# Two-layer trunk: retention/neighbourhood attention, bidirectional SSD, and convolutional gated FFNs

A Trainium2 kernel in Tile, and a series of changes to it. Each change is traced through the code, then its result is given.

The kernel keeps 512 tokens of width 1024 in `E.x` and runs token mixers and gated FFNs on them. Projections split each fp32 operand into a high and a low float32r part, and `mm3` accumulates three matmuls of those parts in PSUM. `mixer1` is a bidirectional state-space mixer over four chunks of 128 tokens: `steps` makes step sizes and prefix sums of log decays, `head` builds the weights inside a chunk, `state` and `inter` carry states between chunks, and `pair` multiplies the weights by the values. In `head` the SP queue broadcasts rows of `pd` into `pb`, ScalarE forms exponents and exponentials, and VectorE selects and multiplies. Tile derives the semaphores and slot waits from the tile accesses, and `E.together` adds explicit edges from the matmuls in `pair` to the multiplies that finish their weights.

## The inputs

The reference program's inputs, by name, type and shape:

~~~text
x: float32 [1, 512, 1024]
norm_mix_pre: float32 [2, 1024]
norm_mix_post: float32 [2, 1024]
norm_ffn_pre: float32 [2, 1024]
norm_ffn_post: float32 [2, 1024]
ab_w_in: float32 [1, 1024, 3584]
ab_ret_decay_logit: float32 [1, 2, 8]
ab_ret_gn_g: float32 [1, 512]
ab_na_rpb: float32 [1, 8, 15, 31]
ab_w_out: float32 [1, 1024, 1024]
c_w_in: float32 [1, 1024, 5184]
c_conv_w: float32 [1, 5, 3072]
c_conv_b: float32 [1, 3072]
c_dt_bias: float32 [1, 2, 32]
c_a_log: float32 [1, 2, 32]
c_d_skip: float32 [1, 32]
c_norm_g: float32 [1, 2048]
c_w_out: float32 [1, 2048, 1024]
ffn_w_up: float32 [2, 1024, 5632]
ffn_conv_w: float32 [2, 3, 5632]
ffn_conv_b: float32 [2, 5632]
ffn_w_down: float32 [2, 2816, 1024]
~~~

## The kernel

This version passes the check below. Parts that the changes do not touch are left out, as marked.

~~~python
from contextlib import ExitStack
import concourse.bass as bass
import concourse.tile as tile
from concourse import mybir
from concourse.masks import make_identity
F32 = mybir.dt.float32
R32 = mybir.dt.float32r
BF16 = mybir.dt.bfloat16
U32 = mybir.dt.uint32
AF = mybir.ActivationFunctionType
ALU = mybir.AluOpType
PSUM = bass.MemoryType.PSUM
DRAM = bass.MemoryType.DRAM
P = 128
S = 512
NT = S // P
D = 1024
KD = D // P
EPS = 1e-6
FFN = 2816
NF = FFN // P
class Env:
    def __init__(self, ctx, tc):
        self.tc, self.nc = tc, tc.nc
        nc = self.nc
        pool = lambda name, bufs, **kw: ctx.enter_context(tc.tile_pool(name=name, bufs=bufs, **kw))
# ... lines 27 to 34 left out
        pool("pad", 1).tile([P, 32], F32, name="pad")
# ... lines 36 to 38 left out
        head = self.const.tile([P, 96 + P], F32, name="head")
# ... lines 40 to 42 left out
        self.x = self.res.tile([P, NT, D], F32, name="x")
        self.xh = self.res.tile([P, KD, S], R32, name="xh")
        self.xl = self.res.tile([P, KD, S], R32, name="xl")
        self.late, self.xs = [], {}
    def wunit(self, src, parts=None):
        nc = self.nc
        st = self.wst.tile([P, 1024], F32, name="wst")
        nc.sync.dma_start(st, src)
        halves = slice(0, 512), slice(512, 1024)
        if parts is None:
            hi, lo = self.whi.tile([P, 1024], R32, name="whi"), self.wlo.tile([P, 1024], R32, name="wlo")
# ... lines 54 to 56 left out
        with self.tc.high_priority(60):
            for j, c in enumerate(halves):
                self.split(parts[j], parts[j + 2], st[:, c])
        return [(parts[j], parts[j + 2]) for j in range(2)]
    def bcast(self, row):
        g = self.gain.tile([P, D], F32, name="gain")
        self.nc.sync.dma_start(g, row.partition_broadcast(P))
        return g
    def split(self, hi, lo, src):
        self.nc.scalar.copy(hi, src)
        self.nc.vector.tensor_tensor(lo, src, hi.bitcast(F32), op=ALU.subtract)
    def mm3(self, out, lh, ll, rh, rl, first, last):
        mm = self.nc.tensor.matmul
        mm(out, lh, rh, start=first, stop=False)
        mm(out, ll, rh, start=False, stop=False)
        mm(out, lh, rl, start=False, stop=last)
    def together(self, products, inputs):
        for m in products:
            for i in inputs:
                self.tc.add_manual_dep(m.ins, i.ins.name, mybir.DependencyInfo(
                    mybir.DependencyClass.Sync, mybir.DependencyReason.DATA))
    def proj_fm(self, out, w, c0=0, c1=S):
        for k in range(KD):
            hi, lo = w[k // 4]
            c = slice(k % 4 * P, k % 4 * P + P)
            self.mm3(out[:, c0:c1], hi[:, c], lo[:, c],
                     self.xh[:, k, c0:c1], self.xl[:, k, c0:c1], k == 0, k == KD - 1)
    def inv_rms(self, name, a, b=None):
        nc = self.nc
        v = self.small.tile([P, 1], F32, name="v_" + name)
        nc.vector.tensor_scalar(v, a, EPS, b, op0=ALU.add, **({"op1": ALU.add} if b is not None else {}))
        r = self.small.tile([P, 1], F32, name="r_" + name)
        nc.gpsimd.tensor_tensor(r, v, self.mhalf, op=ALU.pow)
        return r
    def sumsq(self, src, n, name):
        s = self.small.tile([P, 1], F32, name=name)
        w = src.shape[-1]
        junk = self.tmp.tile([P, w], BF16, name="junk", tag="tmp")
        self.nc.scalar.activation(junk, src, AF.Square, scale=float(n) ** -0.5, accum_out=s)
        return s
    def norm(self, t, g_pre):
        nc = self.nc
        ss = self.sumsq(self.x[:, t, :], D, "ssx")
        r = self.inv_rms("x", ss)
        self.xs[t] = []
        for h in range(2):
            c = slice(h * 512, (h + 1) * 512)
            xs = self.tmp.tile([P, 512], F32, name="xs", tag="tmp")
            nc.vector.scalar_tensor_tensor(xs, self.x[:, t, c], r, g_pre[:, c], op0=ALU.mult, op1=ALU.mult)
            self.xs[t].append(xs)
    def turn(self, t):
        nc = self.nc
        for h, xs in enumerate(self.xs[t]):
            pt = self.px.tile([P, 4, P], F32, name="pt", tag="px")
            for j in range(4):
                nc.tensor.transpose(pt[:, j], xs[:, j * P:(j + 1) * P], self.ident)
            o = (slice(None), slice(h * 4, h * 4 + 4), slice(t * P, (t + 1) * P))
            self.split(self.xh[o], self.xl[o], pt)
    def post_half(self, st, t, n, ps, g_post, eng=None, m=None):
        nc = self.nc
        s = self.sumsq(ps, D, f"ssm{n}")
        if m is None:
            m = self.tmp.tile([P, 512], F32, name="mg", tag="tmp")
        (eng or nc.vector).tensor_tensor(m, ps, g_post[:, n * 512:(n + 1) * 512], op=ALU.mult)
        st.setdefault(t, []).append((s, m))
    def finish(self, steps, st, done):
        for step in steps.split():
            t = int(step[1])
            if step[0] == "x":
                self.post_norm(st, t)
            elif step[0] == "s":
                done(t)
            elif t in self.xs:
                self.turn(t)
    def flush(self):
        if self.late:
            self.late.pop(0)()
    def post_norm(self, st, t):
        nc = self.nc
        (s0, m0), (s1, m1) = st[t]
        r = self.inv_rms("m", s0, s1)
        for h, m in enumerate((m0, m1)):
            xs = self.x[:, t, h * 512:(h + 1) * 512]
            nc.vector.scalar_tensor_tensor(xs, m, r, xs, op0=ALU.mult, op1=ALU.add)
DOWN = ("x0 s0", "x1 s1 t0", "x2 s2 t1", "x3 s3")
LATE = ("t2", "t3")
def down_tm(E, batches, w_dram, act, g_post, done, extra):
# ... lines 144 to 146 left out
    for b, parts in enumerate(batches):
# ... lines 148 to 152 left out
        for t in range(NT):
            tt = slice(t * P, (t + 1) * P)
            for n, k1, w in ws:
                if k1 == 0:
                    late = len(ps) >= NT and last and len(parts) > 1 and t == 0
                    ps[n, t] = (E.px if late else E.mm).tile([P, 512], F32, name="mm", tag="px" if late else "mm")
# ... lines 159 to 166 left out
def ffn(E, w_up, cw, w_down, g_post_row, done):
    nc, tc = E.nc, E.tc
    with ExitStack() as ctx:
        hp = ctx.enter_context(tc.tile_pool(name="ffn_h", bufs=NF))
        cp = ctx.enter_context(tc.tile_pool(name="ffn_c", bufs=1))
        cwt = cp.tile([P, 2, NF, 4], F32, name="cwt")
        nc.sync.dma_start(cwt, cw)
        hs = []
        def conv(ps, s, f):
            w = lambda i: cwt[:, s, f, i:i + 1]
            o = E.tmp.tile([P, S], F32, name=f"cv{s}", tag="tmp")
            nc.scalar.activation(o, ps, AF.Identity, scale=w(1), bias=w(3))
            nc.vector.scalar_tensor_tensor(o[:, 1:], ps[:, :S - 1], w(0), o[:, 1:], op0=ALU.mult, op1=ALU.add)
            nc.vector.scalar_tensor_tensor(o[:, :S - 1], ps[:, 1:], w(2), o[:, :S - 1], op0=ALU.mult, op1=ALU.add)
            return o
        def tail(f, pg, pv):
            g = conv(pg, 0, f)
            nc.scalar.activation(g, g, AF.Gelu_apprx_tanh)
            v = conv(pv, 1, f)
            nc.vector.tensor_tensor(v, g, v, op=ALU.mult)
            h = (hp.tile([P, S], R32, name="hh"), hp.tile([P, S], R32, name="hl"))
            E.split(*h, v)
            hs.append(h)
        extra = lambda i=0: [hp.tile([P, S], R32, name=n) for n in ("hh", "hh", "hl", "hl")]
        w0 = [[E.wunit(w_up[s, f], extra() if 2 * f + s >= 2 else None) for s in range(2)] for f in range(2)]
        p0 = [[E.mm.tile([P, S], F32, name="mm") for s in range(2)] for f in range(2)]
# ... lines 193 to 200 left out
        for f in range(2, NF):
            ps = []
            for s in range(2):
                w = E.wunit(w_up[s, f])
                ps.append(E.mm.tile([P, S], F32, name="mm"))
# ... lines 206 to 225 left out
NPAIR = 4
TOEP = S + 3 * P
NA_PAIRS = ((0, 1), (2, 3), (1, 2), (3, 4), (5, 6), (4, 5), (6, 7))
NA_BLK = ((0, 0, 1), (1, 2, 3), (3, 3, 4), (4, 5, 6))
NA_KIND = (0, 1, 1, 2)
OUT_ORDER = (1, 0, 6, 4, 5, 2, 3, 7)
PAIRS = (
# ... lines 233 to 237 left out
def mixer0(E, w0, w_v, w_fm, tabs, dist_d, logit, gn, bias, w_out, g_post_row, done):
    nc, tc = E.nc, E.tc
    with ExitStack() as ctx:
        pool = lambda name, bufs: ctx.enter_context(tc.tile_pool(name=name, bufs=bufs))
        one, two, sd, bp = pool("m0", 1), pool("m0b", 2), pool("m0s", 7), pool("m0n", 2)
        rot = one.tile([P, 2, S], F32, name="rot")
        nc.sync.dma_start(rot, tabs)
        dist = one.tile([P, TOEP], F32, name="dist")
        nc.sync.dma_start(dist, dist_d)
        bones = one.tile([P, P], F32, name="bones")
# ... lines 248 to 250 left out
        zg = one.tile([P, 48], F32, name="zg")
# ... lines 252 to 254 left out
        lp = log1p_exp_neg(E, lambda n: one.tile([P, 16], F32, name="lp_" + n), z)
        lg = one.tile([P, 2, 8], F32, name="lg")
# ... lines 257 to 259 left out
        rv = one.tile([P, NT, 512], F32, name="rv")
        nvd = E.dram.tile([8, 64, 512], F32, name="nvd")
        for s in range(2):
            ps = [E.mm.tile([P, 512], F32, name="mm") for _ in range(NT)]
# ... lines 264 to 270 left out
            for t in range(NT):
                if s == 0:
                    pv = ps[t].rearrange("p (h d) -> p h d", h=8)
                    mu = E.small.tile([P, 8], F32, name="mu")
# ... lines 275 to 279 left out
                else:
                    nv = E.tmp.tile([P, 512], F32, name="nv", tag="tmp")
# ... lines 282 to 284 left out
        for i, pr in enumerate(NA_PAIRS):
            v = one.tile([P, 512], F32, name=f"nvt{i}")
# ... lines 287 to 289 left out
        cat = [one.tile([P, S], F32, name=f"cat{i}") for i in range(KD)]
        def stack(nm, src):
            ts = []
            for h in range(2):
                t = one.tile([P] + list(src.shape[1:]), R32, name=f"{nm}{h}")
                a, b = slice(h * 64, h * 64 + 64), slice(64 - h * 64, 128 - h * 64)
                nc.scalar.copy(t[a], src[a])
                nc.vector.tensor_tensor(t[b], src[a], t[a].bitcast(F32), op=ALU.subtract)
                ts.append(t)
            return ts
        lows = {}
        zero = E.tmp.tile([P, S], F32, name="zero", tag="tmp")
        nc.gpsimd.memset(zero, 0.0)
        for nm in ("rq", "nk"):
            lows[nm] = [one.tile([P, S], R32, name=f"{nm}l{h}") for h in range(2)]
# ... lines 305 to 307 left out
        def twice(nm, src, scale=1.0):
            ts, ls = [], lows[nm]
            for h in range(2):
                t = one.tile([P, S], R32, name=f"{nm}{h}")
                a, b = slice(h * 64, h * 64 + 64), slice(64 - h * 64, 128 - h * 64)
                nc.scalar.activation(t[a], src[a], AF.Copy, scale=scale)
                nc.vector.scalar_tensor_tensor(ls[h][a], src[a], scale, t[a].bitcast(F32), op0=ALU.mult, op1=ALU.subtract)
                nc.scalar.activation(t[b], src[a], AF.Copy, scale=scale)
                ts.append(t)
            return ts, ls
        def project(p, o, nm):
            i = ("rk", "rq", "rg", "nq", "nk").index(nm)
            w = E.wunit(w_fm[i, p])
            ps = E.mm.tile([P, S], F32, name="mm")
            E.proj_fm(ps, w)
            if i < 2:
                a = E.tmp.tile([P, S], F32, name="ra", tag="tmp")
                b = E.tmp.tile([P, S], F32, name="rb", tag="tmp")
# ... lines 326 to 332 left out
            elif i == 2:
                o[nm] = two.tile([P, S], F32, name=nm)
# ... lines 335 to 339 left out
        def decays(p, o):
            o["toep"] = []
            for h in range(2):
                t = two.tile([P, TOEP], F32, name="toep")
                c = 2 * p + h
                nc.vector.tensor_scalar(t, dist, lg[:, 1, c:c + 1], None, op0=ALU.mult)
                nc.vector.scalar_tensor_tensor(t, dist, lg[:, 0, c:c + 1], t, op0=ALU.mult, op1=ALU.min)
                nc.scalar.activation(t, t, AF.Exp)
                o["toep"].append(t)
        def ret_scores(p, o, i):
            o["sd", i] = []
            for h in range(2):
                ps = E.px.tile([P, S], F32, name="sc", tag="px")
                kt, (qt, ql) = o["rk"][h][:, i * P:(i + 1) * P], o["rq"]
                nc.tensor.matmul(ps, kt, qt[h], start=True, stop=False)
                nc.tensor.matmul(ps, kt, ql[h], start=False, stop=True)
                m = sd.tile([P, S], F32, name="sd", tag="sd")
                w = nc.vector.tensor_tensor(m, ps, o["toep"][h][:, 384 - i * P:384 - i * P + S], op=ALU.mult)
                o["sd", i].append((m, w))
        def ret_values(p, o, i):
            if i == 0:
                o["ry"] = E.px.tile([P, S], F32, name="y", tag="px")
# ... lines 362 to 371 left out
        def ret_norm(p, o):
            y = o["ry"]
            sq = sd.tile([P, S], F32, name="sq", tag="sd")
            nc.scalar.activation(sq, y, AF.Square)
            vp = E.px.tile([P, S], F32, name="var", tag="px")
            nc.tensor.matmul(vp, bones, sq, start=True, stop=True)
            rs = sd.tile([P, S], F32, name="rs", tag="sd")
            nc.vector.tensor_scalar(rs, vp, EPS, None, op0=ALU.add)
            nc.scalar.activation(rs, rs, AF.Sqrt)
            nc.vector.reciprocal(rs, rs)
            nc.gpsimd.tensor_tensor(rs, rs, o["rg"], op=ALU.mult)
            nc.vector.scalar_tensor_tensor(cat[p], y, gnt[:, p:p + 1], rs, op0=ALU.mult, op1=ALU.mult)
        groups = lambda ap: ap.rearrange("p (r g c) -> p g r c", r=8, g=8)
        def nb_softmax(p, o, i):
            h, bb = i // 2, i % 2
            if bb == 0:
                o["bt", h] = bp.tile([P, 3, 256], F32, name="nbias")
                nc.sync.dma_start(o["bt", h], bias[2 * p + h])
            ps = E.px.tile([P, 2, 256], F32, name="sc", tag="px")
            e = sd.tile([P, 2, 256], F32, name="e", tag="sd")
            mx = E.small.tile([P, 2], F32, name="mx")
            sm = E.small.tile([P, 2], F32, name="sm")
            for j in range(2):
# ... lines 395 to 399 left out
                nc.tensor.matmul(pj, qt, groups(kl[h])[:, g0:g0 + 4], start=False, stop=True)
                nc.vector.tensor_tensor_reduce(e[:, j], ps[:, j], o["bt", h][:, NA_KIND[b]], op0=ALU.add, op1=ALU.max,
                                               scale=1.0, scalar=-3e38, accum_out=mx[:, j:j + 1])
            nc.vector.tensor_scalar(mx, mx, -1.0, None, op0=ALU.mult)
            for j in range(2):
                nc.scalar.activation(e[:, j], e[:, j], AF.Exp, bias=mx[:, j:j + 1], accum_out=sm[:, j:j + 1])
            nc.vector.reciprocal(sm, sm)
            for j in range(2):
                nc.vector.tensor_scalar(e[:, j], e[:, j], sm[:, j:j + 1], None, op0=ALU.mult)
            o["e", i] = e
        def nb_weights(p, o, i):
            pt = E.px.tile([P, 2, 2, P], F32, name="pt", tag="px")
            for j in range(2):
                for k in range(2):
                    nc.tensor.transpose(pt[:, j, k], o["e", i][:, j, k * P:(k + 1) * P], E.ident)
            o["w", i] = sd.tile([P, 2, 2, P], F32, name="w", tag="sd")
            (nc.scalar.copy if i % 2 else nc.vector.tensor_copy)(o["w", i], pt)
        def nb_values(p, o):
            y = E.px.tile([P, 4, P], F32, name="y", tag="px")
            for b in range(4):
                for i in range(2):
                    for h in range(2):
                        c = (2 * p + h) * 64
                        nc.tensor.matmul(y[h * 64:h * 64 + 64, b], nvt[NA_BLK[b][1 + i]][:, c:c + 64],
                                         o["w", 2 * h + b // 2][:, b % 2, i], start=i == 0, stop=i == 1)
            nc.scalar.copy(cat[4 + p].rearrange("p (r b c) -> p b r c", r=8, b=4),
                           y.rearrange("p b (r c) -> p b r c", r=8))
# ... lines 427 to 440 left out
        extra = lambda i: [one.tile([P, S], R32, name="x", tag=t) for t in dead[i]] or None
        down_tm(E, ([(0, 2)], [(0, 2), (1, 4)]), w_out, lambda i: (E.xh[:, OUT_ORDER[i]], E.xl[:, OUT_ORDER[i]]), g_post, done, extra)
NG = 4
HPG = 8
SSD_H = NG * HPG
SLOTS = (
# ... lines 447 to 451 left out
TAIL = ("x0 s0", "x1 s1", "x2 s2 t0", "x3 s3 t1")
def mixer1(E, w_dt, w_fm, cw, dtc, cols, mask, w_out, g_post_row, done):
    nc, tc = E.nc, E.tc
    C = P
    H, H2 = SSD_H, 2 * SSD_H
    with ExitStack() as ctx:
        pool = lambda name, bufs: ctx.enter_context(tc.tile_pool(name=name, bufs=bufs))
        one, two, four = pool("m1", 1), pool("m1b", 2), pool("m1d", 4)
        few = pool("m1s", 1)
        few.tile([P, 32], F32, name="pad")
        cwt = few.tile([P, NG, 6, 6], F32, name="cwt")
        nc.sync.dma_start(cwt, cw)
        um = one.tile([P, P], F32, name="um")
        nc.sync.dma_start(um, mask)
        col = few.tile([P, 2, 4 * NG], F32, name="col")
        nc.sync.dma_start(col, cols)
        mean = few.tile([P, 1], F32, name="mean")
        nc.vector.memset(mean, 1.0 / 512)
        xd = E.dram.tile([NT, P, D], F32, name="xd")
        for t in range(NT):
            nc.sync.dma_start(xd[t], E.x[:, t, :])
        tok = one.tile([P, 2, NT, H2], F32, name="tok")
        etot = one.tile([P, H2, NT], F32, name="etot")
        pd = E.dram.tile([H2, S], F32, name="pd")
        yd = E.dram.tile([H2, S], F32, name="yd")
        def steps():
            st = E.wst.tile([P, 512], F32, name="wst")
            nc.sync.dma_start(st, w_dt)
            wh = E.whi.tile([P, 512], R32, name="whi")
            wl = E.wlo.tile([P, 512], R32, name="wlo")
            E.split(wh, wl, st)
            ps = E.mm.tile([P, S], F32, name="mm")
            for k in range(KD):
                c = slice(k * H2, k * H2 + H2)
                E.mm3(ps[:H2], wh[:, c], wl[:, c], E.xh[:, k], E.xl[:, k], k == 0, k == KD - 1)
            bc = few.tile([P, 3], F32, name="bc")
            nc.sync.dma_start(bc, dtc)
            nc.scalar.activation(bc[:, 1:2], bc[:, 1:2], AF.Exp)
            nc.vector.tensor_scalar(bc[:, 1:2], bc[:, 1:2], -1.0, None, op0=ALU.mult)
            half = lambda name: E.tmp.tile([P, 256], F32, name=name, tag="tmp")
            chunks = lambda ap: ap.rearrange("p (c l) -> p c l", c=2)
            z, la, pf, tm = half("z"), half("la"), half("pf"), half("tm")
            for i in range(2):
                nc.scalar.activation(z[i * H2:i * H2 + H2], ps[:H2, i * 256:i * 256 + 256], AF.Identity,
                                     bias=bc[:H2, 0:1])
            with tc.tile_pool(name="lp", bufs=1) as lpp:
                dt = lpp.tile([P, 256], F32, name="dt")
                sw = lpp.tile([P, 256], F32, name="sw")
                ysc = lpp.tile([P, 256], F32, name="ysc")
                msk = half("msk")
                lp = log1p_exp_neg(E, lambda n: lpp.tile([P, 256], F32, name="lp_" + n), z)
                nc.vector.scalar_tensor_tensor(dt, z, 0.0, lp, op0=ALU.max, op1=ALU.add)
                nc.vector.tensor_scalar(la, dt, bc[:, 1:2], None, op0=ALU.mult)
                nc.vector.memset(msk, 1.0)
                nc.vector.memset(chunks(msk)[:, :, 0:1], 0.0)
                nc.vector.tensor_tensor_scan(pf, msk, la, 0.0, op0=ALU.mult, op1=ALU.add)
                ones = lpp.tile([P, P], F32, name="ones")
                diag = lpp.tile([P, 2, P], F32, name="diag")
                tot = lpp.tile([P, 2, 1], F32, name="tot")
                nc.vector.tensor_copy(tot, chunks(pf)[:, :, C - 1:C])
                for i in range(2):
                    r = slice(i * H2 + H, i * H2 + H2)
                    nc.vector.tensor_tensor(pf[r], pf[r], la[r], op=ALU.subtract)
                nc.vector.tensor_tensor(chunks(tm), tot.broadcast_to([P, 2, C]), chunks(pf), op=ALU.subtract)
                et = lpp.tile([P, 2], F32, name="et")
                nc.scalar.activation(et, tot.rearrange("p c o -> p (c o)"), AF.Exp)
                nc.vector.memset(ones, 1.0)
                for c in range(2):
                    nc.vector.tensor_scalar(diag[:, c], E.ident, et[:, c:c + 1], None, op0=ALU.mult)
                pe = E.px.tile([P, 2, P], F32, name="pe", tag="px")
# ... lines 522 to 524 left out
                for i in range(2):
                    r = slice(i * H2, i * H2 + H2)
                    nc.sync.dma_start(pd[:, i * 256:i * 256 + 256], pf[r])
                    f, b = slice(i * H2, i * H2 + H), slice(i * H2 + H, i * H2 + H2)
                    nc.scalar.activation(ysc[f], pf[f], AF.Exp)
                    nc.scalar.activation(ysc[b], tm[b], AF.Exp)
                    nc.scalar.activation(sw[f], tm[f], AF.Exp)
                    nc.scalar.activation(sw[b], pf[b], AF.Exp)
                    nc.sync.dma_start(yd[:, i * 256:i * 256 + 256], ysc[r])
                nc.vector.tensor_tensor(sw, sw, dt, op=ALU.mult)
                ex = lpp.tile([P, 256], F32, name="lp_e")
                nc.vector.tensor_scalar(ex, dt, 1e-20, None, op0=ALU.max)
                nc.scalar.activation(ex, ex, AF.Ln)
                nc.vector.scalar_tensor_tensor(ex, pf, bc[:, 2:3], ex, op0=ALU.mult, op1=ALU.add)
                for i, s in enumerate((ex, sw)):
                    pt = E.px.tile([P, 2, 2, H2], F32, name="pt", tag="px")
                    for c in range(2):
                        nc.tensor.transpose(pt[:, c].rearrange("p i h -> p (i h)"), s[:, c * C:(c + 1) * C], E.ident)
                    nc.scalar.copy(tok[:, i].rearrange("p (i c) h -> p c i h", i=2), pt)
        def rows(i, dr, g, c):
            o = dr * H + g * HPG
            return tok[:, i, c, o:o + HPG].rearrange("p (h o) -> p h o", o=1).broadcast_to([P, HPG, 64])
        hv = lambda ap: ap.rearrange("p (h d) -> p h d", h=HPG)
        def to_tok(src, dst):
            pt = E.px.tile([P, NT, P], F32, name="pt", tag="px")
            for c in range(NT):
                nc.tensor.transpose(pt[:, c], src[:, c * C:(c + 1) * C], E.ident)
            nc.scalar.copy(dst, pt)
        def project(o, i, ps=None):
            g = o["g"]
            if ps is None:
                w = E.wunit(w_fm[g, i])
                ps = E.mm.tile([P, S], F32, name="mm")
                E.proj_fm(ps, w)
            if i >= 6:
                r = four.tile([P, S], F32, name="z")
                o["silu"].append((r, ps, i))
                return
            r = (one if i == 0 else two if i == 1 else four).tile(
                [P, S], F32, name="bf" if i == 0 else "cf" if i == 1 else "xf")
            wc = lambda j: cwt[:, g, i, j:j + 1]
            nc.scalar.activation(r, ps, AF.Identity, scale=wc(2), bias=wc(5))
            for j, d in ((1, 1), (3, -1), (0, 2), (4, -2)):
                a, b = (slice(d, None), slice(0, S - d)) if d > 0 else (slice(0, S + d), slice(-d, None))
                nc.vector.scalar_tensor_tensor(r[:, a], ps[:, b], wc(j), r[:, a], op0=ALU.mult, op1=ALU.add)
            o["silu"].append((r, r, i))
        def silus(o):
# ... lines 572 to 576 left out
            for r, _, i in o["silu"]:
                o["t"][i] = r
                if i == 0:
                    o["bt"] = one.tile([P, NT, P], F32, name="bt")
                    to_tok(r, o["bt"])
                elif 2 <= i < 6:
                    if "x" not in o:
                        o["x"] = two.tile([P, NT, 512], F32, name="xt")
                    to_tok(r, o["x"][:, :, (i - 2) * P:(i - 1) * P])
            o["silu"] = []
        def products(o):
            pg = E.px.tile([P, NT, P], F32, name="pg", tag="px")
            for c in range(NT):
                cc = slice(c * C, (c + 1) * C)
                nc.tensor.matmul(pg[:, c], o["t"][0][:, cc], o["t"][1][:, cc], start=True, stop=True)
            o["gt"] = one.tile([P, NT, P], F32, name="gt")
            nc.scalar.copy(o["gt"], pg)
        def state(o, dr, i):
            g = o["g"]
            c = i if dr == 0 else NT - 1 - i
            xs = E.tmp.tile([P, 512], F32, name="xs", tag="tmp")
            nc.vector.tensor_tensor(hv(xs), hv(o["x"][:, c]), rows(1, dr, g, c), op=ALU.mult)
            ps = E.px.tile([P, 512], F32, name="st", tag="px")
            nc.tensor.matmul(ps, o["bt"][:, c], xs, start=True, stop=True)
            ns = one.tile([P, 512], F32, name=f"state{dr}{i}")
            if i == 0:
                nc.scalar.copy(ns, ps)
            else:
                h = dr * H + g * HPG
                nc.vector.tensor_tensor(hv(ns), hv(o["st"][dr, i - 1]), etot[:, h:h + HPG, c:c + 1].broadcast_to([P, HPG, 64]),
                                        op=ALU.mult)
                nc.vector.tensor_tensor(ns, ps, ns, op=ALU.add)
            o["st"][dr, i] = ns
        def head(o, j):
            g = o["g"]
            h = g * HPG + j
            pb = [three.tile([P, NT, C], F32, name="pb", bufs=5) for _ in range(2)]
            for dr in range(2):
                nc.sync.dma_start(pb[dr], pd[dr * H + h].partition_broadcast(P))
            for dr in range(2):
                for c in range(NT):
                    nc.scalar.activation(pb[dr][:, c], pb[dr][:, c], AF.Identity, scale=1.0 - 2 * dr,
                                         bias=tok[:, 0, c, dr * H + h:dr * H + h + 1])
            nc.vector.copy_predicated(pb[1], um.bitcast(U32).rearrange("p (o l) -> p o l", o=1).broadcast_to([P, NT, C]), pb[0])
            e = three.tile([P, NT, C], F32, name="e")
            nc.scalar.activation(e, pb[1], AF.Exp)
            o["m"][j] = e, nc.vector.tensor_tensor(e, e, o["gt"], op=ALU.mult)
        def inter(o, q):
            g = o["g"]
            ysc = E.gain.tile([P, 2, S], F32, name="gain")
            for j in range(2):
                nc.sync.dma_start(ysc[j * 64:j * 64 + 64],
                                  yd.rearrange("(r h) s -> h r s", r=2)[g * HPG + 2 * q + j].partition_broadcast(64))
            y = ys.tile([P, S], F32, name="y")
            d, x = col[:, 0, g * 4 + q:g * 4 + q + 1], o["t"][2 + q]
            for dr in range(2):
                pi = E.px.tile([P, 3, C], F32, name="pi", tag="px")
                for i in range(NT - 1):
                    c = i + 1 if dr == 0 else NT - 2 - i
                    nc.tensor.matmul(pi[:, c - 1 + dr], o["st"][dr, i][:, q * P:(q + 1) * P],
                                     o["t"][1][:, c * C:(c + 1) * C], start=True, stop=True)
                cc = slice(C, S) if dr == 0 else slice(0, S - C)
                ti = E.tmp.tile([P, 384], F32, name="ti", tag="tmp")
                nc.vector.tensor_tensor(ti, pi.rearrange("p c l -> p (c l)"), ysc[:, dr, cc], op=ALU.mult)
                if dr == 0:
                    nc.vector.tensor_scalar(y[:, :C], x[:, :C], d, None, op0=ALU.mult)
                    nc.vector.scalar_tensor_tensor(y[:, cc], x[:, cc], d, ti, op0=ALU.mult, op1=ALU.add)
                else:
                    nc.vector.tensor_tensor(y[:, cc], y[:, cc], ti, op=ALU.add)
            o["yi"][q] = y
        def pair(o, q):
            f = o["g"] * 4 + q
            y = o["yi"][q]
            py = E.px.tile([P, S], F32, name="py", tag="px")
            ms = [o["m"][2 * q + j] for j in range(2)]
            for c in range(NT):
                for j in range(2):
                    E.together([nc.tensor.matmul(py[j * 64:j * 64 + 64, c * C:(c + 1) * C],
                                                 o["x"][:, c, (2 * q + j) * 64:(2 * q + j + 1) * 64], ms[j][0][:, c],
                                                 start=True, stop=True)], [w for _, w in ms])
            nc.vector.tensor_tensor(y, py, y, op=ALU.add)
            nc.vector.tensor_tensor(y, y, o["t"][6 + q], op=ALU.mult)
            sq = (last if q == 0 else E.tmp).tile([P, S], F32, name="sq", tag="ssq" if q == 0 else "tmp")
# ... lines 660 to 662 left out
            else:
                nc.gpsimd.tensor_tensor(o["sq"], o["sq"], sq, op=ALU.add)
            yh, yl = four.tile([P, S], R32, name="yh"), four.tile([P, S], R32, name="yl")
            nc.scalar.activation(yh, y, AF.Identity, scale=col[:, 1, f:f + 1])
            nc.vector.scalar_tensor_tensor(yl, y, col[:, 1, f:f + 1], yh.bitcast(F32), op0=ALU.mult, op1=ALU.subtract)
            o["y"].append((yh, yl))
        def rms(o):
            pss = E.px.tile([P, NT], F32, name="pss", tag="px")
            for c in range(NT):
                nc.tensor.matmul(pss[:, c:c + 1], o["sq"][:, c * C:(c + 1) * C], mean, start=True, stop=True)
            ss = few.tile([P, NT], F32, name="ss", bufs=2)
            nc.vector.tensor_scalar(ss, pss, EPS, None, op0=ALU.add)
            o["r"] = few.tile([P, NT], F32, name="rg", bufs=2)
            nc.gpsimd.tensor_tensor(o["r"], ss, E.mhalf.broadcast_to([P, NT]), op=ALU.pow)
        def out_mm(o, t, ws):
            ps = E.mm.tile([P, 512], F32, name="mm")
            tt = slice(t * P, (t + 1) * P)
            for k in range(4):
                yh, yl = o["y"][k]
                E.mm3(ps, yh[:, tt], yl[:, tt], *ws[k], k == 0, k == 3)
            return ps
        def out_tile(o, n, t, ws, fin=None, ps=None):
            g = o["g"]
            ns = slice(n * 512, n * 512 + 512)
            if ps is None:
                ps = out_mm(o, t, ws)
            acc, r = E.x[:, t, ns], o["r"][:, t:t + 1]
            if g == 0:
                nc.scalar.activation(acc, ps, AF.Identity, scale=r)
            elif g < NG - 1:
                nc.vector.scalar_tensor_tensor(acc, ps, r, acc, op0=ALU.mult, op1=ALU.add)
            else:
                m = three.tile([P, 512], F32, name="m", tag="e")
                nc.vector.scalar_tensor_tensor(m, ps, r, acc, op0=ALU.mult, op1=ALU.add)
                nc.sync.dma_start(acc, xd[t, :, ns])
                fin(t, n, m)
        def out(o, n):
            ws = E.wunit(w_out[o["g"], n, 0]) + E.wunit(w_out[o["g"], n, 1])
            for t in range(NT):
                out_tile(o, n, t, ws)
        gs = [dict(g=g, t={}, st={}, m={}, yi={}, y=[], silu=[]) for g in range(NG)]
        def tiles(o, *ii):
            for i in ii:
                project(o, i)
            silus(o)
        w0 = [E.wunit(w_fm[0, i]) for i in range(3)]
        p0 = [E.mm.tile([P, S], F32, name="mm") for _ in range(3)]
        for c in range(2):
            for i, (w, ps) in enumerate(zip(w0, p0)):
                E.proj_fm(ps, w, c * 256, c * 256 + 256)
                if c == 0 and i > 0:
# ... lines 714 to 747 left out
        def fin(t, n, m):
            E.post_half(st, t, n, m, g_post, None, four.tile([P, 512], F32, name="mg", tag="z"))
        t4 = lambda pool, tags: [pool.tile([P, 512], R32, name="wo", tag=t) for t in tags]
        xt = two.tile([P, 4, 512], R32, name="wo", tag="xt")
        ws = [E.wunit(w_out[NG - 1, 0, 0]) + E.wunit(w_out[NG - 1, 0, 1]),
              E.wunit(w_out[NG - 1, 1, 0], t4(one, ("state00", "state10", "state01", "state11"))) + E.wunit(w_out[NG - 1, 1, 1], [xt[:, i] for i in range(4)])]
        first = [out_mm(gs[-1], 0, ws[n]) for n in range(2)]
        rms(gs[-1])
# ... lines 756 to 760 left out
def trunk(tc, x, norms, ab, ssd, ffns, out):
    nc = tc.nc
    with ExitStack() as ctx:
        E = Env(ctx, tc)
# ... lines 765 to 774 left out
        def then(row):
            g = []
            def done(t):
                if not g:
                    g.append(E.bcast(row))
                E.norm(t, g[0])
            return done
        def store(t):
            E.xs.pop(t, None)
            for h in range(2):
                c = slice(h * 512, h * 512 + 512)
                nc.sync.dma_start(out[t * P:(t + 1) * P, c], E.x[:, t, c])
        mixer0(E, w0, *ab, norms[0, 1], then(norms[0, 2]))
# ... lines 788 to 792 left out
def _cols(w):
    f = w.shape[1]
    return w.reshape(KD, P, f // P, P).transpose(2, 1, 0, 3).reshape(f // P, P, 1024)
def _rows(w, order=None):
    k, n = w.shape
    w = w.reshape(k // P, P, n // 512, 512)
    if order is not None:
        w = w[list(order)]
    return w.reshape(k // 256, 2, P, n // 512, 512).transpose(3, 0, 2, 1, 4).reshape(n // 512, k // 256, P, 1024)
def _rotary_tables(np):
    half = 32
    inv = np.float32(1.0) / np.float32(10000.0) ** (np.arange(half, dtype=np.float32) / np.float32(half))
    ang = np.arange(S, dtype=np.float32)[:, None] * inv[None].astype(np.float32)
    c, s = np.cos(ang).T.astype(np.float32), np.sin(ang).T.astype(np.float32)
    return np.stack([np.concatenate([c, c, c, c]), np.concatenate([-s, s, -s, s])], 1)
def _na_bias(np, rpb):
    r = np.arange(8)
    out = np.empty((8, P, 3, 256), np.float32)
    for kind, blk in enumerate((0, 1, 3)):
        qc = 16 * blk + np.arange(16)
        kc = min(max(16 * blk - 8, 0), 32) + np.arange(32)
        cs = np.clip(qc - 8, 0, 48)
        valid = (kc[None] >= cs[:, None]) & (kc[None] < cs[:, None] + 16)
        dc = np.clip(kc[None] - qc[:, None], -15, 15) + 15
        dr = r[None] - r[:, None] + 7
        b = rpb[:, dr[:, None, :, None], dc[None, :, None, :]]
        b = np.where(valid[None, None, :, None, :], b, np.float32(-1e30))
        out[:, :, kind] = b.reshape(8, 8, 16, 8, 4, 8).transpose(0, 1, 2, 4, 3, 5).reshape(8, P, 256)
    return out
def _layouts(np, i):
    a = {"x": i["x"][0]}
    a["norms"] = np.stack([i[n] for n in ("norm_mix_pre", "norm_mix_post", "norm_ffn_pre", "norm_ffn_post")], 1)
    w = i["ab_w_in"][0]
    c = lambda j: w[:, 512 * j:512 * j + 512]
    a["ab_v"] = np.stack([_rows(c(2))[0], _rows(c(6))[0]])
    a["ab_fm"] = np.stack([_cols(c(j)) for j in (1, 0, 3, 4, 5)])
    a["ab_rot"] = _rotary_tables(np)
    a["ab_dist"] = np.arange(TOEP, dtype=np.float32)[None] - 384 - np.arange(P, dtype=np.float32)[:, None]
    a["ab_logit"] = i["ab_ret_decay_logit"][0].reshape(16)
    a["ab_gn"] = i["ab_ret_gn_g"][0].reshape(NPAIR, P).T
    a["ab_bias"] = _na_bias(np, i["ab_na_rpb"][0])
    a["ab_out"] = _rows(i["ab_w_out"][0], OUT_ORDER)
    w = i["c_w_in"][0]
    wz, wx, wb, wc, wd = w[:, :2048], w[:, 2048:4096], w[:, 4096:4608], w[:, 4608:5120], w[:, 5120:]
    a["c_dt"] = wd.reshape(KD, P, 2 * SSD_H).transpose(1, 0, 2).reshape(P, 512)
    a["c_fm"] = np.stack([np.concatenate([_cols(wb[:, P * g:P * g + P]), _cols(wc[:, P * g:P * g + P]),
                                          _cols(wx[:, 512 * g:512 * g + 512]), _cols(wz[:, 512 * g:512 * g + 512])])
                          for g in range(NG)])
    cw = np.concatenate([i["c_conv_w"][0], i["c_conv_b"][0][None]])
    xw, bw, cw = cw[:, :2048].reshape(6, NG, 4, P), cw[:, 2048:2560].reshape(6, NG, 1, P), cw[:, 2560:].reshape(6, NG, 1, P)
    a["c_cw"] = np.concatenate([bw, cw, xw], 2).transpose(3, 1, 2, 0)
    sign = np.repeat(np.array([-1, 1], np.float32), SSD_H)
    a["c_dtc"] = np.tile(np.stack([i["c_dt_bias"][0].reshape(-1), i["c_a_log"][0].reshape(-1), sign], 1), (2, 1))
    d = np.repeat(i["c_d_skip"][0].reshape(4 * NG, 2), 64, 1)
    a["c_cols"] = np.stack([d.T, i["c_norm_g"][0].reshape(4 * NG, P).T], 1)
    a["c_mask"] = np.triu(np.ones((P, P), np.float32))
    a["c_out"] = np.stack([_rows(i["c_w_out"][0][512 * g:512 * g + 512]) for g in range(NG)])
    for l in range(2):
        w = i["ffn_w_up"][l]
        a[f"f{l}_up"] = np.stack([_cols(w[:, s * FFN:(s + 1) * FFN]) for s in range(2)])
        cw = np.concatenate([i["ffn_conv_w"][l], i["ffn_conv_b"][l][None]])
        a[f"f{l}_cw"] = cw.reshape(4, 2, NF, P).transpose(3, 1, 2, 0)
        a[f"f{l}_down"] = _rows(i["ffn_w_down"][l])
    return {n: np.ascontiguousarray(v) for n, v in a.items()}
def build(tc, ap, out):
    trunk(
        tc, ap["x"], ap["norms"],
        [ap["ab_" + n] for n in ("v", "fm", "rot", "dist", "logit", "gn", "bias", "out")],
        [ap["c_" + n] for n in ("dt", "fm", "cw", "dtc", "cols", "mask", "out")],
        [[ap[f"f{l}_{n}"] for n in ("up", "cw", "down")] for l in range(2)],
        out,
    )
def kernel(**inputs):
# ... lines 866 to 871 left out
    for n, v in arrays.items():
        feed["in_" + n] = v
        ap[n] = nc.dram_tensor("in_" + n, v.shape, mybir.dt.from_np(v.dtype), kind="ExternalInput").ap()
    out = nc.dram_tensor("out_0", (S, D), F32, kind="ExternalOutput").ap()
    with tile.TileContext(nc) as tc:
        build(tc, ap, out)
    r = run_bass_kernel_spmd(nc, [feed], core_ids=[0])
    return r.results[0]["out_0"].reshape(1, S, D)
~~~

## The check

Each version is built for the chip and then run in the instruction-level simulator with its race detector on. The run must end, and the outputs must be finite and agree with the reference within bounds. A version can fail by a data race (a PSUM bank conflict among them), a semaphore race, a deadlock, NaN or inf, wrong values, a read of memory that it has not written, or a refusal by the build. The simulator fills memory that was never written with NaN and refuses most reads of bytes that still belong to an earlier tile. Tile gives a tile its slot at its first write; tiles of one tag take their slots in the order in which the code first writes them, while other ready work may be reordered; a deadlock over slots is found when the kernel is built.

## Change 1, to the kernel above

~~~diff
--- before.py
+++ after.py
@@ -615,7 +615,7 @@
                 nc.sync.dma_start(pb[dr], pd[dr * H + h].partition_broadcast(P))
             for dr in range(2):
                 for c in range(NT):
-                    nc.scalar.activation(pb[dr][:, c], pb[dr][:, c], AF.Identity, scale=1.0 - 2 * dr,
+                    nc.scalar.activation(pb[dr][:, c], pb[dr][:, c], AF.Exp, scale=1.0 - 2 * dr,
                                          bias=tok[:, 0, c, dr * H + h:dr * H + h + 1])
             nc.vector.copy_predicated(pb[1], um.bitcast(U32).rearrange("p (o l) -> p o l", o=1).broadcast_to([P, NT, C]), pb[0])
             e = three.tile([P, NT, C], F32, name="e")
~~~

The change replaces `AF.Identity` by `AF.Exp` in the per-chunk activations over `pb` in `head`, leaving the later activation of `pb[1]` into `e` as it was. Two things are to be checked: whether each selected entry is exponentiated exactly once between the load from `pd` and the multiply by `o["gt"]`, and whether entries of `pb[0]` and `pb[1]` that `um` discards stay out of `e`.

A kept entry now meets `AF.Exp` in the per-chunk pass over `pb` and again in `nc.scalar.activation(e, pb[1], AF.Exp)`. On the diagonal with dt = 0.5 the first gives 0.5 and the second 1.65. That is a fault of values, and on a chip it would spoil the output, but it lies later in `head` than the next one.

The eight per-chunk activations cover whole 128 x 128 squares, before `copy_predicated` has chosen a side. In `pb[0]` an entry with s > l has the exponent pf[l] - pf[s] + ln dt[s]. `la` is negative, so pf[l] - pf[s] is a sum of up to 127 positive steps dt * exp(a_log), and nothing clamps it. `pb[1]` has the mirror case at s < l.

A zero `z` already gives dt = 0.693. With exp(a_log) = 2 that is 1.386 per token, and 65 tokens pass 88.7, where exp leaves fp32. The activation writes inf into `pb[dr][:, c]`. The masked copy would keep it out of `e`, but the inf has been produced before that copy.

Verdict: it produces NaN or inf.

Result: the version produced NaN or inf.

~~~text
NonfiniteError: dt.float32@pb_6008_set:[[512, 128], [1, 128]]_acted has 635 nonfinite elements, 3.875732421875%
~~~

## Change 2, to the kernel above

~~~diff
--- before.py
+++ after.py
@@ -6,7 +6,6 @@
 F32 = mybir.dt.float32
 R32 = mybir.dt.float32r
 BF16 = mybir.dt.bfloat16
-U32 = mybir.dt.uint32
 AF = mybir.ActivationFunctionType
 ALU = mybir.AluOpType
 PSUM = bass.MemoryType.PSUM
@@ -470,7 +469,8 @@
         xd = E.dram.tile([NT, P, D], F32, name="xd")
         for t in range(NT):
             nc.sync.dma_start(xd[t], E.x[:, t, :])
-        tok = one.tile([P, 2, NT, H2], F32, name="tok")
+        tok = one.tile([P, 3, NT, H2], F32, name="tok")
+        ddt = one.tile([P, NT, H], F32, name="ddt")
         etot = one.tile([P, H2, NT], F32, name="etot")
         pd = E.dram.tile([H2, S], F32, name="pd")
         yd = E.dram.tile([H2, S], F32, name="yd")
@@ -484,7 +484,7 @@
             for k in range(KD):
                 c = slice(k * H2, k * H2 + H2)
                 E.mm3(ps[:H2], wh[:, c], wl[:, c], E.xh[:, k], E.xl[:, k], k == 0, k == KD - 1)
-            bc = few.tile([P, 3], F32, name="bc")
+            bc = few.tile([P, 2], F32, name="bc")
             nc.sync.dma_start(bc, dtc)
             nc.scalar.activation(bc[:, 1:2], bc[:, 1:2], AF.Exp)
             nc.vector.tensor_scalar(bc[:, 1:2], bc[:, 1:2], -1.0, None, op0=ALU.mult)
@@ -532,15 +532,12 @@
                     nc.scalar.activation(sw[b], pf[b], AF.Exp)
                     nc.sync.dma_start(yd[:, i * 256:i * 256 + 256], ysc[r])
                 nc.vector.tensor_tensor(sw, sw, dt, op=ALU.mult)
-                ex = lpp.tile([P, 256], F32, name="lp_e")
-                nc.vector.tensor_scalar(ex, dt, 1e-20, None, op0=ALU.max)
-                nc.scalar.activation(ex, ex, AF.Ln)
-                nc.vector.scalar_tensor_tensor(ex, pf, bc[:, 2:3], ex, op0=ALU.mult, op1=ALU.add)
-                for i, s in enumerate((ex, sw)):
+                for i, s in enumerate((pf, dt, sw)):
                     pt = E.px.tile([P, 2, 2, H2], F32, name="pt", tag="px")
                     for c in range(2):
                         nc.tensor.transpose(pt[:, c].rearrange("p i h -> p (i h)"), s[:, c * C:(c + 1) * C], E.ident)
                     nc.scalar.copy(tok[:, i].rearrange("p (i c) h -> p c i h", i=2), pt)
+            nc.vector.tensor_tensor(ddt, tok[:, 1, :, :H], tok[:, 1, :, H:], op=ALU.subtract)
         def rows(i, dr, g, c):
             o = dr * H + g * HPG
             return tok[:, i, c, o:o + HPG].rearrange("p (h o) -> p h o", o=1).broadcast_to([P, HPG, 64])
@@ -595,7 +592,7 @@
             g = o["g"]
             c = i if dr == 0 else NT - 1 - i
             xs = E.tmp.tile([P, 512], F32, name="xs", tag="tmp")
-            nc.vector.tensor_tensor(hv(xs), hv(o["x"][:, c]), rows(1, dr, g, c), op=ALU.mult)
+            nc.vector.tensor_tensor(hv(xs), hv(o["x"][:, c]), rows(2, dr, g, c), op=ALU.mult)
             ps = E.px.tile([P, 512], F32, name="st", tag="px")
             nc.tensor.matmul(ps, o["bt"][:, c], xs, start=True, stop=True)
             ns = one.tile([P, 512], F32, name=f"state{dr}{i}")
@@ -610,17 +607,20 @@
         def head(o, j):
             g = o["g"]
             h = g * HPG + j
-            pb = [three.tile([P, NT, C], F32, name="pb", bufs=5) for _ in range(2)]
+            pb = [three.tile([P, S], F32, name="pb", bufs=3) for _ in range(2)]
             for dr in range(2):
                 nc.sync.dma_start(pb[dr], pd[dr * H + h].partition_broadcast(P))
-            for dr in range(2):
-                for c in range(NT):
-                    nc.scalar.activation(pb[dr][:, c], pb[dr][:, c], AF.Identity, scale=1.0 - 2 * dr,
-                                         bias=tok[:, 0, c, dr * H + h:dr * H + h + 1])
-            nc.vector.copy_predicated(pb[1], um.bitcast(U32).rearrange("p (o l) -> p o l", o=1).broadcast_to([P, NT, C]), pb[0])
             e = three.tile([P, NT, C], F32, name="e")
-            nc.scalar.activation(e, pb[1], AF.Exp)
-            o["m"][j] = e, nc.vector.tensor_tensor(e, e, o["gt"], op=ALU.mult)
+            ds = ys.tile([P, NT, C], F32, name="ds")
+            for c in range(NT):
+                cc = slice(c * C, (c + 1) * C)
+                nc.scalar.activation(e[:, c], pb[0][:, cc], AF.Identity, scale=-1.0, bias=tok[:, 0, c, h:h + 1])
+                nc.vector.scalar_tensor_tensor(e[:, c], pb[1][:, cc], tok[:, 0, c, H + h:H + h + 1], e[:, c],
+                                               op0=ALU.subtract, op1=ALU.max)
+                nc.scalar.activation(ds[:, c], um, AF.Identity, scale=ddt[:, c, h:h + 1], bias=tok[:, 1, c, H + h:H + h + 1])
+            nc.scalar.activation(e, e, AF.Exp, scale=-1.0)
+            nc.vector.tensor_tensor(e, e, o["gt"], op=ALU.mult)
+            o["m"][j] = e, nc.vector.tensor_tensor(e, e, ds, op=ALU.mult)
         def inter(o, q):
             g = o["g"]
             ysc = E.gain.tile([P, 2, S], F32, name="gain")
@@ -841,8 +841,7 @@
     cw = np.concatenate([i["c_conv_w"][0], i["c_conv_b"][0][None]])
     xw, bw, cw = cw[:, :2048].reshape(6, NG, 4, P), cw[:, 2048:2560].reshape(6, NG, 1, P), cw[:, 2560:].reshape(6, NG, 1, P)
     a["c_cw"] = np.concatenate([bw, cw, xw], 2).transpose(3, 1, 2, 0)
-    sign = np.repeat(np.array([-1, 1], np.float32), SSD_H)
-    a["c_dtc"] = np.tile(np.stack([i["c_dt_bias"][0].reshape(-1), i["c_a_log"][0].reshape(-1), sign], 1), (2, 1))
+    a["c_dtc"] = np.tile(np.stack([i["c_dt_bias"][0].reshape(-1), i["c_a_log"][0].reshape(-1)], 1), (2, 1))
     d = np.repeat(i["c_d_skip"][0].reshape(4 * NG, 2), 64, 1)
     a["c_cols"] = np.stack([d.T, i["c_norm_g"][0].reshape(4 * NG, P).T], 1)
     a["c_mask"] = np.triu(np.ones((P, P), np.float32))
~~~

The change replaces the masked copy in `head` with a max of two exponents and a step blend `ds`, stores `pf`, `dt` and `sw` in `tok`, and gives `pb` three slots. Two things are to be checked: whether `e` and `ds` take the direction `um` prescribes on each side of the diagonal, and whether `pb` and `ds` regain their slots before later heads need them.

`pf` falls along a chunk, since `la` is negative. The activation on `pb[0]` writes pf_f[s] - pf_f[l] into `e`, which is at least 0 for s <= l and at most 0 beyond. The vector line takes the max with pf_b[l] - pf_b[s], whose signs are the reverse; on the diagonal both are 0. The max is thus the forward exponent where `um` is 1 and the backward one where it is 0, and `scale=-1.0` keeps `AF.Exp` at 1 or below. `ds` is `um` times `ddt` plus the backward `dt`: forward `dt` where `um` is 1, backward elsewhere. `ddt` is written in `steps` after all three planes of `tok`.

A head takes two of the three `pb` slots. Their only readers are its own four activations and four vector ops, so both return once those finish. These ops write `e`, whose slot an earlier head's matmuls in `pair` free, and neither they nor those matmuls need a later head's `pb`. `ds` is last read by the same head's final multiply, so even one slot would serve. `e` keeps its tag and its last reader in `pair`, and the stored instruction is that final multiply.

Verdict: it passes the check.

Result: the version passed the check.

## Change 3, to the kernel above

~~~diff
--- before.py
+++ after.py
@@ -615,12 +615,11 @@
                 nc.sync.dma_start(pb[dr], pd[dr * H + h].partition_broadcast(P))
             for dr in range(2):
                 for c in range(NT):
-                    nc.scalar.activation(pb[dr][:, c], pb[dr][:, c], AF.Identity, scale=1.0 - 2 * dr,
+                    nc.scalar.activation(pb[dr][:, c], pb[dr][:, c], AF.Exp, scale=1.0 - 2 * dr,
                                          bias=tok[:, 0, c, dr * H + h:dr * H + h + 1])
             nc.vector.copy_predicated(pb[1], um.bitcast(U32).rearrange("p (o l) -> p o l", o=1).broadcast_to([P, NT, C]), pb[0])
             e = three.tile([P, NT, C], F32, name="e")
-            nc.scalar.activation(e, pb[1], AF.Exp)
-            o["m"][j] = e, nc.vector.tensor_tensor(e, e, o["gt"], op=ALU.mult)
+            o["m"][j] = e, nc.vector.tensor_tensor(e, pb[1], o["gt"], op=ALU.mult)
         def inter(o, q):
             g = o["g"]
             ysc = E.gain.tile([P, 2, S], F32, name="gain")
~~~

The change applies `AF.Exp` in the per-chunk activations over `pb` in `head`, drops the later activation, and multiplies `pb[1]` by `o["gt"]` into `e`. Two things are to be checked: whether entries of `pb[0]` and `pb[1]` on the side `um` discards, whatever their size after `AF.Exp`, stay out of `e`, and whether each kept entry is exponentiated exactly once before the multiply.

`um` is 1 for s <= l. `copy_predicated` overwrites that side of `pb[1]` with `pb[0]` and leaves the other side alone, so no discarded entry reaches `e`, whatever its size. The eight activations, however, run earlier and over both sides. For s > l the exponent in `pb[0]` is ln dt[s] plus the sum of dt * exp(a_log) over s - l tokens, up to 127 of them; `pb[1]` has the same growth at s < l.

No line bounds that sum. At `z` = 0, dt is 0.693; with exp(a_log) = 2 the exponent passes 88.7 after 65 tokens, and fp32 has no finite exp beyond it. `AF.Exp` then writes inf into `pb[dr][:, c]`, and NaN or inf is a failure of the check.

Each kept entry meets `AF.Exp` once, in the per-chunk pass, and `nc.vector.tensor_tensor(e, pb[1], o["gt"], op=ALU.mult)` multiplies the finished factor. On a chip the infs would lie only in entries that the copy drops, so the output would be unharmed; the simulated run still meets them before the copy.

Verdict: it produces NaN or inf.

Result: the version produced NaN or inf.

~~~text
NonfiniteError: dt.float32@pb_6005_set:[[512, 128], [1, 128]]_acted has 635 nonfinite elements, 3.875732421875%
~~~
